# A change to a kernel

A Trainium2 kernel in Tile for eight cores. Each change is traced through the code before it is run; then its result is given, and at the end why.

## The inputs

From the reference program:

~~~python
D_MODEL = 1024
BATCH = 1
SEQ = 1024
DEPTH = 1
N_HEADS = 8
QK_NOPE_DIM = 64
QK_ROPE_DIM = 32
QK_DIM = QK_NOPE_DIM + QK_ROPE_DIM
V_DIM = 64
Q_LORA = 256
KV_LORA = 256
ROPE_THETA = 10000.0
Q_BLOCK = 128
F_GROUPS = 4
F_GROUP_DIM = 128
F_DIM = F_GROUPS * F_GROUP_DIM
N_BRANCH = 2
IN_DIM = Q_LORA + KV_LORA + QK_ROPE_DIM + F_DIM + N_BRANCH * D_MODEL
SPLITS = (Q_LORA, Q_LORA + KV_LORA, Q_LORA + KV_LORA + QK_ROPE_DIM, Q_LORA + KV_LORA + QK_ROPE_DIM + F_DIM)
PEER_HEADS = 8
PEER_NKEYS = 128
PEER_EXPERTS = PEER_NKEYS * PEER_NKEYS
PEER_QDIM = 256
PEER_HALF = PEER_QDIM // 2
PEER_TOPK = 16
PEER_CHUNK = 128
DN_ALPHA = (2.0 * DEPTH) ** 0.25
DN_BETA = (8.0 * DEPTH) ** -0.25
LN_EPS = 1e-5
RMS_EPS = 1e-6
kernel_name = "hybrid_mla_fnet_peer_deepnorm_encoder"
_drawn_inputs = setup_float32
def setup_float32(seed: int = 0) -> dict:
    key = jax.random.key(0)
    ks = jax.random.split(key, 24)
    f32 = jnp.float32
    def nrm(k, shape, scale):
        return jax.random.normal(k, shape, f32) * scale
    L = DEPTH
    return {
        'x': nrm(ks[0], (BATCH, SEQ, D_MODEL), 1.0),
        'ln0_g': 1.0 + nrm(ks[1], (D_MODEL,), 0.02),
        'ln0_b': nrm(ks[2], (D_MODEL,), 0.02),
        'w_in': nrm(ks[3], (L, D_MODEL, IN_DIM), D_MODEL ** -0.5),
        'b_in': nrm(ks[4], (L, IN_DIM), 0.02),
        'q_norm_g': 1.0 + nrm(ks[5], (L, Q_LORA), 0.02),
        'kv_norm_g': 1.0 + nrm(ks[6], (L, KV_LORA), 0.02),
        'w_uq': nrm(ks[7], (L, Q_LORA, N_HEADS * QK_DIM), Q_LORA ** -0.5),
        'w_uk': nrm(ks[8], (L, KV_LORA, N_HEADS * QK_NOPE_DIM), KV_LORA ** -0.5),
        'w_uv': nrm(ks[9], (L, KV_LORA, N_HEADS * V_DIM), DN_BETA * KV_LORA ** -0.5),
        'w_o_attn': nrm(ks[10], (L, N_HEADS * V_DIM, D_MODEL), (N_HEADS * V_DIM) ** -0.5),
        'w_fourier': nrm(ks[11], (L, F_DIM, D_MODEL), DN_BETA * F_DIM ** -0.5),
        'w_out': nrm(ks[12], (L, D_MODEL, D_MODEL), DN_BETA * D_MODEL ** -0.5),
        'b_out': nrm(ks[13], (L, D_MODEL), 0.02),
        'ln1_g': 1.0 + nrm(ks[14], (L, D_MODEL), 0.02),
        'ln1_b': nrm(ks[15], (L, D_MODEL), 0.02),
        'peer_w_q': nrm(ks[16], (L, D_MODEL, PEER_HEADS * PEER_QDIM), D_MODEL ** -0.5),
        'peer_keys': nrm(ks[17], (L, PEER_HEADS, 2, PEER_NKEYS, PEER_HALF), PEER_HALF ** -0.5),
        'peer_w_u': nrm(ks[18], (L, PEER_EXPERTS, D_MODEL), D_MODEL ** -0.5),
        'peer_w_v': nrm(ks[19], (L, PEER_EXPERTS, D_MODEL), DN_BETA),
        'ln2_g': 1.0 + nrm(ks[20], (L, D_MODEL), 0.02),
        'ln2_b': nrm(ks[21], (L, D_MODEL), 0.02),
    }
def setup_float32(seed=0):
    import zlib
    import numpy as np
    out = dict(_drawn_inputs(seed))
    spreads = {}
    factors = {'b_in': 3.416, 'q_norm_g': 8.0, 'kv_norm_g': 8.0, 'ln2_g': 2.958, 'ln2_b': 2.748}
    for name, (base, spread) in spreads.items():
        noise = np.random.default_rng([zlib.crc32(name.encode()), seed]).standard_normal(out[name].shape)
        drawn = base * np.exp(spread * noise) if base else spread * noise
        out[name] = __import__('jax').numpy.asarray(drawn.astype(out[name].dtype))
    for name, factor in factors.items():
        out[name] = (out[name] * factor).astype(out[name].dtype)
    return out
def setup_inputs():
    return {k: jnp.asarray(v).astype(jnp.bfloat16) for k, v in setup_float32(0).items()}
~~~

## The kernel

This version passes the check below. Parts that the changes do not touch are left out, as marked.

~~~python
import math
import ml_dtypes
import numpy as np
import concourse.bass as bass
import concourse.tile as tile
from concourse import mybir
from concourse.kernels.custom_comms.mesh import (
    tile_mesh_allgather_device,
    tile_mesh_alltoall_device,
    tile_mesh_reducescatter_device,
)
BF = mybir.dt.bfloat16
F32 = mybir.dt.float32
HF = mybir.dt.float16
I32 = mybir.dt.int32
ALU = mybir.AluOpType
ACT = mybir.ActivationFunctionType
AX = mybir.AxisListType
GROUPS = [list(range(8))]
WORLD = ("core_a", "core_b", "hbm")
ALPHA = 2.0 ** 0.25
LN_EPS = 1e-5
RMS_EPS = 1e-6
PAIRS = [(i, j) for i in range(16) for j in range(16) if (i + 1) * (j + 1) <= 16]
NC_ = len(PAIRS)
def input_shard_spec():
    return {
        "x": (None, WORLD, None),
        "peer_w_q": (None, None, WORLD),
        "peer_keys": (None, WORLD, None, None, None),
        "peer_w_u": (None, WORLD, None),
        "peer_w_v": (None, WORLD, None),
    }
def _tables():
    s = np.arange(512)
    out = np.zeros((8, 128, 4, 2, 2, 64), np.float32)
    for r in range(8):
        for e in range(2):
            j = 128 * r + 2 * np.arange(64) + e
            ang = 2 * np.pi * ((s[:, None] * j[None, :]) % 1024) / 1024.0
            out[r, :, :, e, 0] = np.cos(ang).reshape(4, 128, 64).transpose(1, 0, 2)
            out[r, :, :, e, 1] = np.sin(ang).reshape(4, 128, 64).transpose(1, 0, 2)
    dft_s = out.reshape(8 * 128, 4 * 256).astype(np.float16)
    d = np.arange(128)
    ang = 2 * np.pi * ((d[:, None] * d[None, :]) % 128) / 128.0
    sc = 1.0 / math.sqrt(1024 * 128)
    small = np.zeros((128, 7, 128), np.float32)
    small[:, 0] = np.eye(128)
    small[:, 1] = np.cos(ang) * sc
    small[:, 2] = -np.sin(ang) * sc
    small[:, 3:5] = np.repeat(np.arange(16), 16).reshape(1, 2, 128)
    small[:, 5:7] = np.repeat(np.arange(128), 2).reshape(1, 2, 128)
    small = small.reshape(128, 896).astype(np.float16)
    pos = np.arange(1024, dtype=np.float32)
    inv = 1.0 / (10000.0 ** (np.arange(0, 32, 2, dtype=np.float32) / 32))
    a = (pos[:, None] * inv[None, :].astype(np.float32)).astype(np.float32)
    rope = np.concatenate([np.cos(a), np.cos(a), -np.sin(a), np.sin(a)], axis=1).astype(np.float32)
    ints = np.zeros((128, 128 + NC_), np.int32)
    ints[:, :128] = np.arange(128)
    ints[:, 128:] = [i * 16 + j for i, j in PAIRS]
    return dft_s, small, rope, ints
def kernel(tc, ins, outs):
    nc = tc.nc
    out = outs[0]
    dft_s, small, rope, ints = _tables()
    t_dft = nc.inline_tensor(dft_s, name="tab_dft")
    t_small = nc.inline_tensor(small, name="tab_small")
    t_rope = nc.inline_tensor(rope, name="tab_rope")
    t_oct = nc.inline_tensor(np.kron(np.eye(16), np.full((8, 8), 0.125)).astype(np.float32), name="tab_oct")
    t_perm = nc.inline_tensor(np.eye(128)[:, [16 * q + p for p in range(16) for q in range(8)]].astype(ml_dtypes.bfloat16), name="tab_perm")
    t_ints = nc.inline_tensor(ints, name="tab_ints")
    pid = nc.sync.partition_id()
    V, S, G, T = nc.vector, nc.scalar, nc.gpsimd, nc.tensor
    def rowb(name):
        ap = ins[name]
        ap = ap[0, :] if len(ap.shape) == 2 else ap[:]
        return ap.partition_broadcast(128)
    def after(dma, first):
        tc.add_manual_dep(dma.ins, first.ins.name,
                          mybir.DependencyInfo(mybir.DependencyClass.Sync, mybir.DependencyReason.DATA), reason="issue order")
    with (
        tc.sbuf_pool(name="per", bufs=1) as per,
        tc.psum_pool(name="ps", bufs=1) as psp,
    ):
        def one(name):
            return psp.tile([128, 512], F32, name=name, tag="one", bufs=8)
        def oneh(name, dt=HF):
            return psp.tile([128, 1024], dt, name=name, tag="one", bufs=8)
        early_cm = tc.sbuf_pool(name="early", bufs=1)
        early = early_cm.__enter__()
        x_sb = early.tile([128, 1024], BF, name="x_sb", tag="x_sb")
        for n in range(2):
            (nc.scalar if n else nc.sync).dma_start(x_sb[:, 512 * n:512 * n + 512], ins["x"][0, :, 512 * n:512 * n + 512])
        gb8 = early.tile([16, 128], BF, name="gb8")
        for i, name in enumerate(("ln0_g", "ln0_b")):
            nc.scalar.dma_start(gb8[8 * i:8 * i + 8], ins[name][:].rearrange("(k p) -> k p", k=8))
        rows2 = early.tile([128, 2, 1024], BF, name="rows2")
        brow = early.tile([1, 1024], BF, name="brow")
        b_in = early.tile([1, 3104], BF, name="b_in")
        qrow = early.tile([1, 512], BF, name="qrow")
        def row(dst, name, q=nc.scalar):
            ap = ins[name]
            q.dma_start(dst, ap[:, :] if len(ap.shape) == 2 else ap[:].unsqueeze(0))
        row(b_in[:], "b_in")
        row(qrow[:, 256:512], "kv_norm_g")
        zt = early.tile([128, 512], HF, name="zt")
# ... lines 107 to 111 left out
        csm = per.tile([128, 7, 128], HF, name="csm")
        nc.sync.dma_start(csm[:, 0:3], t_small[:, 0:384].rearrange("p (a b) -> p a b", a=3))
        ident = csm[:, 0, :]
        wa = early.tile([128, 8, 544], BF, name="wa", tag="RA", bufs=1)
        wz = early.tile([128, 8, 512], BF, name="wz", tag="RZ", bufs=1)
        nc.sync.dma_start(wa[:, :, 256:544], w_in[:, :, 256:544])
        nc.sync.dma_start(wa[:, :, 0:256], w_in[:, :, 0:256])
        w_ukv = early.tile([128, 2, 2, 512], BF, name="w_ukv", tag="w_ukv")
        w_uk, w_uv = w_ukv[:, 0], w_ukv[:, 1]
        nc.sync.dma_start(w_uk, ins["w_uk"][0].rearrange("(k p) c -> p k c", p=128))
        row(qrow[:, 0:256], "q_norm_g", nc.sync)
        rp = early.tile([128, 64], F32, name="rp")
        nc.sync.dma_start(rp[:], t_rope[bass.ds(pid * 128, 128), :])
        nc.sync.dma_start(w_uv, ins["w_uv"][0].rearrange("(k p) c -> p k c", p=128))
        w_uq = early.tile([128, 2, 768], BF, name="w_uq")
        nc.sync.dma_start(w_uq[:], ins["w_uq"][0].rearrange("(k p) c -> p k c", p=128))
        nc.sync.dma_start(wz[:], w_in[:, :, 544:1056])
        wg = [per.tile([128, 4, 2048], BF, name=f"wg{i}", tag=f"W1{i}") for i in range(2)]
        row(brow[:], "b_out", nc.sync)
        identb = per.tile([128, 128], BF, name="identb")
        G.tensor_copy(identb[:], ident)
        b16 = early.tile([16, 128], BF, name="b16")
        b_ap = ins["b_in"]
        b_ap = b_ap[0, :] if len(b_ap.shape) == 2 else b_ap[:]
        nc.sync.dma_start(b16[:], b_ap[1056:3104].rearrange("(k p) -> k p", p=128))
        nc.sync.dma_start(wg[0][:, :, 1024:1280], w_in[:, 0:4, 2080:2336])
        small_rest = t_small[:, 384:].rearrange("p (a b) -> p a b", a=4)
        ones_row = per.tile([1, 128], BF, name="ones_row")
        V.memset(ones_row[:], 1.0)
        twos_row = per.tile([1, 128], HF, name="twos_row")
        V.memset(twos_row[:], 2.0 / ALPHA)
        first = early.tile([128, 128], BF, name="first")
        V.memset(first[:], 0.0)
        V.memset(first[0:1, :], 1.0)
        neghalf = per.tile([128, 1], F32, name="neghalf")
        V.memset(neghalf[:], -0.5)
        epst = per.tile([128, 1], F32, name="epst")
        V.memset(epst[:], LN_EPS)
        krp = early.tile([128, 128], HF, name="krp", tag="krp")
        G.memset(krp[:], 0.0)
        G.memset(krp[:, 96:97], 1.0)
        send_v = early.tile([128, 8, 65], HF, name="send_v")
        G.memset(send_v[:, :, 64:65], 1.0)
        def rstd_of(pool, var_ap, eps, name, mul=None):
            t1 = pool.tile([128, 1], F32, name=name + "_v", bufs=1)
            if mul is None:
                V.tensor_scalar(t1[:], var_ap, eps, None, ALU.add)
            else:
                V.tensor_scalar(t1[:], var_ap, mul, eps, ALU.mult, ALU.add)
            t2 = pool.tile([128, 1], F32, name=name + "_r", bufs=1)
            G.tensor_tensor(t2[:], t1[:], neghalf[:], ALU.pow)
            return t2
        def norm_stats(pool, src, name, p=slice(0, 128)):
            st = pool.tile([128, 2, 6], F32, name=name + "_st", bufs=1)
            V.bn_stats(st[p, 0, :], src[p, 0:512])
            V.bn_stats(st[p, 1, :], src[p, 512:1024])
            mv = pool.tile([128, 2], F32, name=name + "_mv", bufs=1)
            V.bn_aggr(mv[p], st[p].rearrange("p a b -> p (a b)"))
            return mv
        def warm_up(n):
            w = one("warm")
            for _ in range(n):
                T.matmul(w[:], zt[:, 0:128], zt[:], start=True, stop=True)
        order_cm = tc.manual_schedule(engines={mybir.EngineType.PE, mybir.EngineType.DVE, mybir.EngineType.Activation})
        order_cm.__enter__()
        def fourth(ap, n, l):
            return ap[:, n * 512:(n + 1) * 512].rearrange("t (p l) -> t l p", l=4)[:, l]
        ones = early.tile([128, 128], HF, name="ones")
        G.memset(ones[:], 1.0)
        dg0 = early.tile([128, 5, 128], HF, name="dg0", tag="xn")
        warm_up(9)
        warm_up(2)
        mv0 = norm_stats(early, x_sb, "ln0")
        rs0 = rstd_of(early, mv0[:, 1:2], LN_EPS, "ln0")
        nm0 = early.tile([128, 1], F32, name="nm0")
        V.tensor_scalar(nm0[:], mv0[:, 0:1], -1.0, None, ALU.mult)
        V.tensor_scalar(dg0[:, 0], ident, rs0[:], None, ALU.mult)
        V.tensor_scalar(dg0[:, 1], ident, nm0[:], rs0[:], ALU.mult, ALU.mult)
        hT = early.tile([128, 8, 128], HF, name="hT", tag="hT")
        pts = [one("hT_ps") for _ in range(2)]
        gbp = one("gbp")
        gbT = early.tile([128, 16], F32, name="gbT")
        for n in range(2):
            for j in range(4):
                k = 4 * n + j
                T.matmul(pts[n][:, j * 128:(j + 1) * 128], x_sb[:, k * 128:(k + 1) * 128], dg0[:, 0], start=True, stop=False)
                T.matmul(pts[n][:, j * 128:(j + 1) * 128], ones[:], dg0[:, 1], start=False, stop=True)
            if n == 0:
                T.matmul(gbp[:, 0:16], gb8[:], ident[0:16, 0:16], start=True, stop=True)
                V.tensor_copy(gbT[:], gbp[:, 0:16])
        for j in range(4):
            for n in range(2):
                k = 4 * n + j
                src = pts[n][:, j * 128:(j + 1) * 128]
                if n:
                    V.tensor_scalar(hT[:, k, :], src, gbT[:, k:k + 1], gbT[:, 8 + k:9 + k], ALU.mult, ALU.add)
                else:
                    S.activation(hT[:, k, :], src, ACT.Identity, bias=gbT[:, 8 + k:9 + k], scale=gbT[:, k:k + 1])
        warm_up(1)
        id2 = early.tile([128, 128], HF, name="id2")
        G.tensor_tensor(id2[:], ident, ident, ALU.add)
        def proj_steps(ps, w, c0, n, b0_, cuts):
            T.matmul(ps, ones_row[:], b_in[:, b0_:b0_ + n], start=True, stop=False)
            for k in (0, 4, 1, 5, 2, 6, 3, 7):
                T.matmul(ps, hT[:, k, :], w[:, k, c0:c0 + n], start=False, stop=(k == 7))
                if k in cuts:
                    yield
            yield
        def proj(ps, w, c0, n, b0_):
            next(proj_steps(ps, w, c0, n, b0_, ()))
        send_k = early.tile([128, 8, 128], HF, name="send_k")
        KT = early.tile([128, 8, 1024], HF, name="KT")
        p_kv = one("p_kv")
        proj(p_kv[:, 0:288], wa, 256, 288, 256)
        p_qg = one("p_qg")
        T.matmul(p_qg[:], ones_row[:], qrow[:], start=True, stop=True)
        qg = early.tile([128, 512], BF, name="qg")
        ss = early.tile([128, 2], F32, name="ss")
        sq = early.tile([128, 256], F32, name="sq", bufs=2)
        S.activation(sq[:], p_kv[:, 0:256], ACT.Square, accum_out=ss[:, 1:2])
        S.copy(qg[:], p_qg[:])
        kr = early.tile([128, 32], F32, name="kr")
        V.tensor_copy(kr[:], p_kv[:, 256:288])
        ka = early.tile([128, 32], F32, name="ka")
        kb = early.tile([128, 32], F32, name="kb")
        V.tensor_tensor(ka[:], kr[:], rp[:, 0:32], ALU.mult)
        V.tensor_tensor(kb[:, 0:16], kr[:, 16:32], rp[:, 32:48], ALU.mult)
        rkv = rstd_of(early, ss[:, 1:2], RMS_EPS, "rkv", mul=1.0 / 256)
        V.tensor_tensor(kb[:, 16:32], kr[:, 0:16], rp[:, 48:64], ALU.mult)
        V.tensor_tensor(krp[:, 64:96], ka[:], kb[:], ALU.add)
        p_cq = one("p_cq")
        proj(p_cq[:, 0:256], wa, 0, 256, 0)
        cn = early.tile([128, 512], HF, name="cn")
        V.scalar_tensor_tensor(cn[:, 256:512], p_kv[:, 0:256], rkv[:], qg[:, 256:512], ALU.mult, ALU.mult)
        ptk_ = oneh("krT_ps")
        T.transpose(ptk_[:, 0:128], krp[:], ident)
        krs = early.tile([128, 128], HF, name="krs")
        S.copy(krs[64:128], ptk_[64:128, 0:128])
        krA = early.tile([128, 8, 128], HF, name="krA")
        tile_mesh_allgather_device(tc, krA[64:97], krs[64:97], "R p f -> S p R f", replica_groups=GROUPS, stream="kr")
        def shared_keys(h, copy):
            copy(KT[64:97, :, h * 128:(h + 1) * 128], krA[64:97])
        sq2 = early.tile([128, 256], F32, name="sq", bufs=2)
        S.activation(sq2[:], p_cq[:, 0:256], ACT.Square, accum_out=ss[:, 0:1])
        g1 = early.tile([128, 1024], BF, name="g1", tag="g01")
        b1 = early.tile([128, 1024], BF, name="b1", tag="b01")
        def spread_row(i, n):
            pgb = one("pgb")
            T.matmul(pgb[:], first[:], rows2[:, i, n * 512:(n + 1) * 512], start=True, stop=True)
            return (g1, b1)[i][:, n * 512:(n + 1) * 512], pgb
        spread = [spread_row(0, 0), spread_row(0, 1)]
        pt = oneh("cT_ps")
        T.transpose(pt[:, 0:128], cn[:, 256:384], ident)
        T.transpose(pt[:, 128:256], cn[:, 384:512], ident)
        cT = early.tile([128, 2, 128], HF, name="cT")
        V.tensor_copy(cT[:].rearrange("p a b -> p (a b)"), pt[:, 0:256])
        for dst, ps in spread:
            S.copy(dst, ps[:])
        spread = [spread_row(1, 0), spread_row(1, 1)]
        rq = rstd_of(early, ss[:, 0:1], RMS_EPS, "rq", mul=1.0 / 256)
        V.scalar_tensor_tensor(cn[:, 0:256], p_cq[:, 0:256], rq[:], qg[:, 0:256], ALU.mult, ALU.mult)
        rpq = early.tile([128, 64], F32, name="rpq")
        G.tensor_scalar(rpq[:], rp[:], 96.0 ** -0.5, None, ALU.mult)
        ptc = oneh("ptc")
        cqT = early.tile([128, 2, 128], HF, name="cqT")
        for i in range(2):
            pk = one("pk")
            for h in range(4):
                for k in range(2):
                    T.matmul(pk[0:64, h * 128:(h + 1) * 128], w_uk[:, k, (4 * i + h) * 64:(4 * i + h + 1) * 64], cT[:, k, :], start=(k == 0), stop=(k == 1))
            if i == 0:
                S.copy(spread[0][0], spread[0][1][:])
            kcopy = S.copy(send_k[0:64, 4 * i:4 * i + 4, :].rearrange("p a b -> p (a b)"), pk[0:64, 0:512])
            tile_mesh_allgather_device(tc, KT[0:64, :, 512 * i:512 * i + 512], send_k[0:64, 4 * i:4 * i + 4].rearrange("p a b -> p (a b)"), "R p f -> S p R f", replica_groups=GROUPS, stream=f"k{i}")
        S.copy(spread[1][0], spread[1][1][:])
        after(nc.sync.dma_start(wg[1][:, :, 1024:1280], w_in[:, 4:8, 2080:2336]), kcopy)
        for i in range(2):
            after(nc.sync.dma_start(wg[i][:, :, 1280:1536], w_in[:, 4 * i:4 * i + 4, 2336:2592]), kcopy)
        T.transpose(ptc[:, 0:128], cn[:, 0:128], ident)
        T.transpose(ptc[:, 128:256], cn[:, 128:256], ident)
        V.tensor_copy(cqT[:].rearrange("p a b -> p (a b)"), ptc[:, 0:256])
        pv = one("pv")
        for k in range(2):
            T.matmul(pv[:], cT[:, k, :], w_uv[:, k, :], start=(k == 0), stop=(k == 1))
        qa = early.tile([128, 8, 97], HF, name="qa")
        q1 = early.tile([128, 8, 32], F32, name="q1")
        q2 = early.tile([128, 8, 32], F32, name="q2")
        QT = early.tile([97, 8, 128], HF, name="QT")
        heads = w_uq[:].rearrange("p k (h f) -> p k h f", h=8)
        p_qr = one("p_qr")
        for k in range(2):
            T.matmul(p_qr[:, 0:256], cqT[:, k, :], heads[:, k, :, 64:96], start=(k == 0), stop=(k == 1))
        qr = p_qr[:, 0:256].rearrange("p (h f) -> p h f", h=8)
        p_qn = one("p_qn")
        for k in range(2):
            T.matmul(p_qn[:], cqT[:, k, :], heads[:, k, :, 0:64], start=(k == 0), stop=(k == 1))
        S.activation(qa[:, :, 0:64], p_qn[:].rearrange("p (h f) -> p h f", h=8), ACT.Copy, scale=96.0 ** -0.5)
        for i in range(2):
            hs = slice(4 * i, 4 * i + 4)
            V.tensor_tensor(q1[:, hs], qr[:, hs], rpq[:, 0:32].unsqueeze(1).broadcast_to([128, 4, 32]), ALU.mult)
            V.tensor_tensor(q2[:, hs, 0:16], qr[:, hs, 16:32], rpq[:, 32:48].unsqueeze(1).broadcast_to([128, 4, 16]), ALU.mult)
            V.tensor_tensor(q2[:, hs, 16:32], qr[:, hs, 0:16], rpq[:, 48:64].unsqueeze(1).broadcast_to([128, 4, 16]), ALU.mult)
            V.tensor_tensor(qa[:, hs, 64:96], q1[:, hs], q2[:, hs], ALU.add)
        for h in range(3):
            shared_keys(h, V.tensor_copy)
# ... lines 317 to 320 left out
        bg = early.tile([128, 16], F32, name="bg")
        V.tensor_scalar(bg[:], bgp[:, 0:16], 0.5, None, ALU.mult)
        p_z = one("p_z")
        z_steps = proj_steps(p_z[:], wz, 0, 512, 544, (1, 6))
        def turn_queries(i):
            ptq = oneh("ptq")
            for h in range(4):
                T.transpose(ptq[0:96, h * 128:(h + 1) * 128], qa[:, 4 * i + h, 0:96], ident)
            S.copy(QT[0:96, 4 * i:4 * i + 4].rearrange("p a b -> p (a b)"), ptq[0:96, 0:512])
        QT2 = early.tile([97, 8, 128], HF, name="QT2", tag="x_sb")
        oT_in = early.tile([128, 8, 64], HF, name="oT_in")
        mx = early.tile([128, 8, 2], F32, name="mx")
        dft = early.tile([128, 4, 2, 128], HF, name="dft", tag="dft")
        gt = early.tile([128, 2048], HF, name="gt")
        def pass_a(h):
            first = None
            for n in range(2):
                pa = one("pa")
                mm = T.matmul(pa[:], QT[0:96, h, :], KT[0:96, 4 * n:4 * n + 4, h * 128:(h + 1) * 128], start=True, stop=True)
                first = first or mm
                V.tensor_reduce(mx[:, h, n:n + 1], pa[:], axis=AX.X, op=ALU.max, negate=True)
            V.tensor_tensor(qa[:, h, 96:97], mx[:, h, 0:1], mx[:, h, 1:2], ALU.min)
            return first
        def turn_q(h):
            ptq2 = oneh("ptq2")
            T.transpose(ptq2[0:97, 0:128], qa[:, h, :], ident)
            S.copy(QT2[:, h, :], ptq2[0:97, 0:128])
        PTs = {}
        def pass_b(h):
            PT = early.tile([128, 1024], HF, name="PT", tag="PT", bufs=3)
            PTs[h] = PT
            for n in range(2):
                pb = one("pb")
                for r in range(4):
                    T.matmul(pb[:, r * 128:(r + 1) * 128], KT[0:97, 4 * n + r, h * 128:(h + 1) * 128], QT2[:, h, :], start=True, stop=True)
                S.activation(PT[:, n * 512:(n + 1) * 512], pb[:], ACT.Exp)
        def values(h):
            for r in range(8):
                T.matmul(pos[h // 4][:, (h % 4) * 65:(h % 4) * 65 + 65], PTs[h][:, r * 128:(r + 1) * 128], Vt[:, r, h * 65:(h + 1) * 65], start=(r == 0), stop=(r == 7))
        def gate_steps(n):
            for j in range(4):
                c = 4 * n + j
                pg = one("pg")
                cols = pg[:, 0:128]
                for k in range(8):
                    T.matmul(cols, wg[k // 4][:, k % 4, c * 128:(c + 1) * 128], hT[:, k, :], start=(k == 0), stop=(k == 7))
                yield S.activation(gt[:, c * 128:(c + 1) * 128], cols, ACT.Tanh, bias=bg[:, c:c + 1], scale=0.5)
        def gate(n):
            for act in gate_steps(n):
                pass
            return act
# ... lines 372 to 374 left out
        Vt = early.tile([128, 8, 520], HF, name="Vt", tag="RA", bufs=1)
# ... lines 376 to 381 left out
        zs = early.tile([128, 512], HF, name="zs")
        zcopy = S.copy(zs[:], p_z[:])
        evz = early.tile([128, 8, 512], HF, name="evz", tag="RZ", bufs=1)
# ... lines 385 to 392 left out
        turn_q(1)
        pos = [one("po0"), None]
        rc = early.tile([128, 2, 4], F32, name="rc")
        oT = early.tile([128, 4, 128], HF, name="oT")
        def finish_o(i):
            po4 = pos[i][:, 0:260].rearrange("p (h v) -> p h v", h=4)
            V.reciprocal(rc[:, i, :].unsqueeze(2), po4[:, :, 64:65])
            V.tensor_tensor(oT_in[:, 4 * i:4 * i + 4, :], po4[:, :, 0:64], rc[:, i, :].unsqueeze(2).broadcast_to([128, 4, 64]), ALU.mult)
        def turn_o(i):
            pto = oneh("pto")
            of = oT_in[:, 4 * i:4 * i + 4, :].rearrange("p h v -> p (h v)")
            for k in range(2):
                T.transpose(pto[:, k * 128:(k + 1) * 128], of[:, k * 128:(k + 1) * 128], ident)
            V.tensor_scalar(oT[:, 2 * i:2 * i + 2].rearrange("p a b -> p (a b)"), pto[:, 0:256], 1.0 / ALPHA, None, ALU.mult)
        def load(dst, src, h):
            after(nc.sync.dma_start(dst, src), firsts[h])
        for h in range(8):
# ... lines 410 to 412 left out
            if h == 1:
                for n, i, h0 in ((3, 1, 3), (0, 0, 4), (0, 1, 4), (1, 0, 4), (1, 1, 4)):
                    load(wg[i][:, :, n * 512:(n + 1) * 512], w_in[:, 4 * i:4 * i + 4, 1056 + n * 512:1568 + n * 512], h0)
                wo = per.tile([128, 16, 1024], BF, name="wo", tag="W2")
# ... lines 417 to 420 left out
                keys = per.tile([128, 2, 128], BF, name="keys")
                wq = per.tile([128, 8, 256], BF, name="wq")
# ... lines 423 to 435 left out
            if h == 6:
                zd = early.tile([128, 4, 512], HF, name="zd", tag="w_ukv")
                V.tensor_tensor(zd[:], evz[:, 0:4], evz[:, 4:8], ALU.subtract)
                V.tensor_tensor(evz[:, 0:4], evz[:, 0:4], evz[:, 4:8], ALU.add)
            if h < 2:
                next(steps)
# ... lines 442 to 446 left out
        UV = early.tile([128, 4, 2, 128], HF, name="UV", tag="mb")
        for g in range(4):
            pu = one("pu")
            for e in range(2):
                for c in range(4):
                    T.matmul(pu[:, e * 128:(e + 1) * 128], (zd if e else evz)[:, c, g * 128:(g + 1) * 128], dft[:, c, e, :], start=(c == 0), stop=(c == 3))
            V.tensor_copy(UV[:, g].rearrange("p c (m e) -> p e c m", e=2), pu[:, 0:256].rearrange("p (e c m) -> p e c m", e=2, c=2))
            if g == 2:
# ... lines 455 to 458 left out
        yT = early.tile([128, 4, 128], HF, name="yT")
        py = one("py")
        for g in range(4):
            T.matmul(py[:, g * 128:(g + 1) * 128], csm[:, 1, :], UV[:, g, 0, :], start=True, stop=False)
            T.matmul(py[:, g * 128:(g + 1) * 128], csm[:, 2, :], UV[:, g, 1, :], start=False, stop=True)
        V.tensor_scalar(yT[:].rearrange("p a b -> p (a b)"), py[:], 1.0 / ALPHA, None, ALU.mult)
        next(steps1)
        gated = next(steps1)
        wu = ins["peer_w_u"][0].rearrange("(a b) d -> b a d", b=128)
        wraw = [per.tile([128, 8, 1024], BF, name=f"wraw{i}", tag=f"W1{i}") for i in range(2)]
# ... lines 469 to 471 left out
        m1 = early.tile([128, 1024], F32, name="m1", tag="f4", bufs=2)
        m2 = early.tile([128, 1024], F32, name="m2", tag="f4", bufs=2)
        mT = early.tile([128, 8, 128], HF, name="mT", tag="xn")
        keysT = per.tile([128, 2, 128], BF, name="keysT")
        for ps_name, k0, src, dst, g0 in (("pyf", 4, yT, m2, 1024), ("pya", 0, oT, m1, 0)):
            for n in range(2):
                sl = slice(n * 512, (n + 1) * 512)
                ps = one(ps_name)
                for j in range(4):
                    c = 4 * n + j
                    for k in range(4):
                        T.matmul(ps[:, j * 128:(j + 1) * 128], wo[:, k0 + k, c * 128:(c + 1) * 128], src[:, k, :], start=(k == 0), stop=(k == 3))
                V.scalar_tensor_tensor(dst[:, sl], gt[:, g0 + n * 512:g0 + n * 512 + 512], 1.0, ps[:], ALU.add, ALU.mult)
                if k0 == 0:
                    V.tensor_tensor(mT[:, 4 * n:4 * n + 4].rearrange("p a b -> p (a b)"), m1[:, sl], m2[:, sl], ALU.add)
        pr = [(one("pr0"), slice(0, 512)), (one("pr1"), slice(512, 768)), (one("pr2"), slice(768, 1024))]
        def mix(i, k0, k1):
            ps, sl = pr[i]
            for k in range(k0, k1):
                T.matmul(ps[:, 0:sl.stop - sl.start], mT[:, k, :], wo[:, 8 + k, sl], start=False, stop=(k == 7))
        st1 = early.tile([128, 3, 6], F32, name="st1")
        def residual(i):
            ps, sl = pr[i]
            V.bn_stats(st1[:, i, :], ps[:, 0:sl.stop - sl.start])
        for ps, sl in pr:
            T.matmul(ps[:, 0:sl.stop - sl.start], twos_row[:], brow[:, sl], start=True, stop=False)
# ... lines 498 to 508 left out
        wuT = per.tile([128, 16, 8, 128], BF, name="wuT", tag="W2")
        turned = {}
        def turn_wu(a):
            ptw = turned[a] = oneh("ptw", BF)
            for k in range(8):
                T.transpose(ptw[:, k * 128:(k + 1) * 128], fourth(wraw[0][:, a, :], k // 4, k % 4), identb[:])
        def keep_wu(a, copy):
            copy(wuT[:, a].rearrange("p k b -> p (k b)"), turned[a][:])
        mv1 = early.tile([128, 2], F32, name="mv1")
        V.bn_aggr(mv1[:], st1[:].rearrange("p a b -> p (a b)"))
        rs1 = rstd_of(early, mv1[:, 1:2], LN_EPS * 4 / ALPHA ** 2, "ln1")
        t1 = early.tile([128, 1024], HF, name="t1", tag="PT", bufs=3)
        dg = early.tile([128, 128], HF, name="dg", tag="krp")
        h1_b = per.tile([128, 1024], HF, name="h1_b")
        KS = ((0, 2), (2, 4), (4, 8))
        h1T = [per.tile([128, k1 - k0, 128], HF, name=f"h1T{g}") for g, (k0, k1) in enumerate(KS)]
        XT = [per.tile([128, 8, k1 - k0, 128], HF, name=f"XT{g}") for g, (k0, k1) in enumerate(KS)]
        def block(k):
            g = 0 if k < 2 else 1 if k < 4 else 2
            return XT[g][:, :, k - KS[g][0], :]
        for a in range(3):
            turn_wu(a)
        keep_wu(0, S.copy)
        for i, (ps, cs) in enumerate(pr):
            V.scalar_tensor_tensor(t1[:, cs], ps[:, 0:cs.stop - cs.start], mv1[:, 0:1], g1[:, cs], ALU.subtract, ALU.mult)
            if i == 0:
                V.tensor_scalar(dg[:], ident, rs1[:], None, ALU.mult)
        for n in range(2):
            pts = []
            for g in range(2 * n, n + 2):
                k0, k1 = KS[g]
                pts.append(one("h1T_ps"))
                for k in range(k0, k1):
                    ps = pts[-1][:, (k - k0) * 128:(k - k0 + 1) * 128]
                    T.matmul(ps, fourth(b1, n, k % 4), first[:], start=True, stop=False)
                    T.matmul(ps, fourth(t1, n, k % 4), dg[:], start=False, stop=True)
            for g in range(2 * n, n + 2):
                k0, k1 = KS[g]
                (V.tensor_copy if g else S.copy)(h1T[g][:].rearrange("p a b -> p (a b)"), pts[g - 2 * n][:, 0:(k1 - k0) * 128])
                tile_mesh_allgather_device(tc, XT[g][:].rearrange("p r k t -> p r (k t)"), h1T[g][:].rearrange("p k t -> p (k t)"),
                                           "R p f -> S p R f", replica_groups=GROUPS, stream=f"x{g}")
# ... lines 550 to 552 left out
        for a in range(2, 6):
            if a > 4:
                turn_wu(a)
            keep_wu(a, S.copy if a % 2 else V.tensor_copy)
        V.scalar_tensor_tensor(h1_b[:], t1[:], rs1[:], b1[:], ALU.mult, ALU.add)
        order_cm.__exit__(None, None, None)
        early_cm.__exit__(None, None, None)
        router_order = tc.manual_schedule(engines={mybir.EngineType.PE, mybir.EngineType.DVE, mybir.EngineType.Activation})
        router_order.__enter__()
        late_cm = tc.sbuf_pool(name="late", bufs=1, reuse_waits="tile")
        late = late_cm.__enter__()
        cint = late.tile([128, 128 + NC_], I32, name="cint")
        qT = late.tile([128, 2, 1024], HF, name="qT", tag="gr0")
# ... lines 566 to 584 left out
        def load_blocks(raw, a0, n_a, first):
            blocks = raw.rearrange("p a d -> p (a d)").rearrange("p (m n f) -> p m n f", n=2, f=128)
            for n in range(2):
                for q in range(4):
                    dma = nc.sync.dma_start(blocks[32 * q:32 * q + 32, :, n, :], wub[n, q, :, 4 * a0:4 * (a0 + n_a)])
                    if first is not None:
                        after(dma, first)
        def shuffle_wu(a, raw):
            for m in range(4):
                V.transpose(wuT[:, a, :, 32 * m:32 * m + 32],
                            raw[:, 256 * m:256 * m + 256].rearrange("p (n i l) -> p n l i", n=2, l=4))
# ... lines 596 to 601 left out
        hg = late.tile([128, 16, 8, 8, 16], BF, name="hg", tag="hg")
        def product_steps(i0, i1):
            for i in range(i0, i1):
                a, n = divmod(i, 2)
                ph = one("ph")
                for k in range(8):
                    T.matmul(ph[:], wuT[:, a, k, :], block(k)[:, :, 64 * n:64 * n + 64], start=(k == 0), stop=(k == 7))
                    if k < 7:
                        yield
                S.activation(hg[:, a, 4 * n:4 * n + 4].rearrange("p q r t -> p r q t"), ph[:].rearrange("p (r q t) -> p r q t", r=8, q=4), ACT.Gelu)
                yield
        def products(i0, i1):
            for _ in product_steps(i0, i1):
                pass
        steps0 = product_steps(0, 4)
        sp = late.tile([128, 16, 128], F32, name="sp", tag="sp")
# ... lines 618 to 627 left out
        sv = late.tile([128, 8, 2, 16], F32, name="sv")
        def top16(pairs):
            for o, i, _ in pairs:
                V.max(o[:, 0:8], i)
            for o, i, w in pairs:
                V.match_replace(w, o[:, 0:8], i, -3.0e38)
            for o, _, w in pairs:
                V.max(o[:, 8:16], w)
        for h in range(8):
            top16([(sv[:, h, c, :], sp[:, 2 * h + c, :], late.tile([128, 128], F32, name="sp2", bufs=2)[:]) for c in range(2)])
        si_i = late.tile([128, 256], I32, name="si_i")
        V.tensor_scalar(si_i[:], sv[:].rearrange("p a b c -> p (a b c)").bitcast(I32), 127, None, ALU.bitwise_and)
        si2 = late.tile([128, 2, 8, 16, 2], HF, name="si2")
        for j in range(2):
            V.tensor_copy(si2[:, :, :, :, j], si_i[:].rearrange("p (h c i) -> p c h i", h=8, c=2))
        cand = late.tile([128, 8, NC_], F32, name="cand")
        o = 0
        for i0, i1 in ((0, 1), (1, 2), (2, 3), (3, 4), (4, 5), (5, 8), (8, 16)):
            n, w = i1 - i0, 16 // (i0 + 1)
            V.tensor_tensor(cand[:, :, o:o + n * w].rearrange("p h (a b) -> p h a b", a=n),
                            sv[:, :, 0, i0:i1].unsqueeze(3).broadcast_to([128, 8, n, w]),
                            sv[:, :, 1, 0:w].unsqueeze(2).broadcast_to([128, 8, n, w]), ALU.add)
            o += n * w
        V.scalar_tensor_tensor(cand[:].bitcast(I32), cand[:].bitcast(I32), -256,
                               cint[:, 128:].unsqueeze(1).broadcast_to([128, 8, NC_]), ALU.bitwise_and, ALU.bitwise_or)
        cv = late.tile([128, 8, 16], F32, name="cv")
        for h in range(0, 8, 2):
            top16([(cv[:, h + i, :], cand[:, h + i, :], late.tile([128, NC_], F32, name="cd2", bufs=2)[:]) for i in range(2)])
        dv = late.tile([128, 8, 16], F32, name="dv")
# ... lines 657 to 660 left out
        ex = late.tile([128, 8, 16], F32, name="ex")
        S.activation(ex[:], dv[:], ACT.Exp)
        ij = late.tile([128, 2, 8, 16], I32, name="ij")
        cvi = cv[:].bitcast(I32)
        V.tensor_scalar(ij[:, 0], cvi, 4, 15, ALU.logical_shift_right, ALU.bitwise_and)
        V.tensor_scalar(ij[:, 1], cvi, 15, None, ALU.bitwise_and)
        ijf = late.tile([128, 2, 8, 16], HF, name="ijf")
        V.tensor_copy(ijf[:], ij[:])
        route = late.tile([128, 8, 3, 16], HF, name="route")
        io16 = csm[:, 3:5, :].rearrange("p a b -> p (a b)").rearrange("p (i k) -> p i k", i=16).unsqueeze(1).broadcast_to([128, 8, 16, 16])
        for c in range(2):
            eq = late.tile([128, 8, 16, 16], HF, name="eq", tag="gr1")
# ... lines 673 to 675 left out
            for w in (8, 4, 2):
                V.tensor_tensor(eq[:, :, 0:w, :], eq[:, :, 0:w, :], eq[:, :, w:2 * w, :], ALU.add)
            V.tensor_tensor(route[:, :, c, :], eq[:, :, 0, :], eq[:, :, 1, :], ALU.add)
        wlast = late.tile([128, 2, 1024], BF, name="wlast", tag="gr1")
        load_blocks(wlast[:], 14, 2, None)
        sm = late.tile([128, 8], F32, name="sm")
        V.reduce_sum(sm[:], ex[:], axis=AX.X)
        rsm = late.tile([128, 8], F32, name="rsm")
        V.reciprocal(rsm[:], sm[:])
        V.tensor_tensor(route[:, :, 2, :], ex[:], rsm[:].unsqueeze(2).broadcast_to([128, 8, 16]), ALU.mult)
        rin = late.tile([128, 8, 3, 16], HF, name="rin")
# ... lines 687 to 693 left out
        rch = late.tile([128, 3, 8, 16], HF, name="rch")
        V.tensor_copy(rch[:], rin[:].rearrange("p r c k -> p c r k"))
        rT = late.tile([128, 3, 128], HF, name="rT")
# ... lines 697 to 704 left out
        LR = {}
        def hot(c, t0):
            return rT[:, c, t0:t0 + 8].rearrange("p (t j) -> p t j", j=2).unsqueeze(2).broadcast_to([128, 4, 128, 2])
        def onehots(v):
            L = late.tile([128, 4, 128, 2], HF, name="L", tag="L", bufs=2)
            R = late.tile([128, 4, 128, 2], HF, name="R", tag="R", bufs=2)
            V.tensor_tensor(L[:], iota2, hot(1, v * 8), ALU.is_equal)
            V.tensor_tensor(R[:], iota2, hot(0, v * 8), ALU.is_equal)
            LR[v] = (L, R)
            return V.tensor_tensor(R[:], R[:], hot(2, v * 8), ALU.mult)
        def gate_group(u):
            q, uu = divmod(u, 4)
            if uu == 0:
                gsl.append(late.tile([128, 8, 16, 16], BF, name="gs", tag="gs", bufs=2))
            L, R = LR[u // 2]
# ... lines 720 to 725 left out
            if uu == 3:
                if q % 4 == 0:
                    grt.append(late.tile([128, 4, 8, 16, 16], BF, name=f"gr{q // 4}", tag=f"gr{q // 4}"))
# ... lines 729 to 731 left out
        wv = [per.tile([128, 8, 1024], BF, name=f"wv{i}", tag=f"W1{i}") for i in range(2)]
# ... lines 733 to 735 left out
        def weigh(p, a):
            hv = hg[:, a:a + 8, p]
            V.tensor_tensor(hv, hv, gr[p][:, :, a:a + 8, :].rearrange("p r a t -> p a r t"), ALU.mult)
# ... lines 739 to 742 left out
        for v in range(16):
            if v:
                for _ in range(7 + v % 2 if v < 15 else 12):
                    next(steps)
            gate_group(2 * v)
# ... lines 748 to 752 left out
            if v in (1, 3, 5, 7, 9):
                a = 11 + v // 2
                shuffle_wu(a, wlast[:, a - 14] if a > 13 else wraw[1][:, a - 8])
            if v > 13:
                weigh(v - 14, 0)
        ysum = [late.tile([128, 1024], BF, name=f"ysum{i}") for i in range(2)]
        ysq6 = late.tile([128, 128], BF, name="ysq6")
        ysq7 = late.tile([128, 8, 128], BF, name="ysq7", tag="R", bufs=2)
        o_b = late.tile([128, 1024], BF, name="o_b")
        gb2 = late.tile([128, 2, 1024], BF, name="gb2", tag="sp")
        after(nc.sync.dma_start(gb2[:, 0], rowb("ln2_g")), whole_xt[2])
        after(nc.sync.dma_start(gb2[:, 1], rowb("ln2_b")), whole_xt[2])
        gbq = late.tile([128, 2, 128], BF, name="gbq")
        for i, name in enumerate(("ln2_g", "ln2_b")):
            after(nc.sync.dma_start(gbq[:, i, :], ins[name][0].rearrange("(q f) -> q f", q=8).unsqueeze(0).broadcast_to([16, 8, 128])), whole_xt[2])
        h1q = late.tile([128, 2, 128], HF, name="h1q")
        for i in range(2):
            after(nc.sync.dma_start(h1q[:, i, :], h1_b[96 + 16 * i:112 + 16 * i, :].rearrange("p (q f) -> p q f", q=8)), whole_xt[2])
        octs = late.tile([128, 128], F32, name="octs")
        after(nc.sync.dma_start(octs[:], t_oct[:, :]), whole_xt[2])
        perm = late.tile([128, 128], BF, name="perm")
        after(nc.sync.dma_start(perm[:], t_perm[:, :]), whole_xt[2])
        r2 = late.tile([128, 1024], F32, name="r2", tag="gs", bufs=2)
        t2 = late.tile([128, 1024], F32, name="t2", tag="gs", bufs=2)
        def finish(i):
            p = (slice(0, 64), slice(64, 96))[i]
            V.scalar_tensor_tensor(r2[p], h1_b[p], ALPHA, ysum[i][p], ALU.mult, ALU.add)
            mv2 = norm_stats(late, r2, f"ln2{i}", p)
            sd = late.tile([128, 1], F32, name=f"sd{i}")
            S.activation(sd[p], mv2[p, 1:2], ACT.Sqrt, bias=epst[p])
            rs2 = late.tile([128, 1], F32, name=f"rs2{i}")
            V.reciprocal(rs2[p], sd[p])
            V.scalar_tensor_tensor(t2[p], r2[p], mv2[p, 0:1], gb2[p, 0], ALU.subtract, ALU.mult)
            V.scalar_tensor_tensor(o_b[p], t2[p], rs2[p], gb2[p, 1], ALU.mult, ALU.add)
            oall = late.tile([128, 8, 1024], BF, name="oall1", tag="gr0") if i else per.tile([128, 8, 1024], BF, name="oall0", tag="W2")
            tile_mesh_allgather_device(tc, oall[p], o_b[p], "R p f -> S p R f", replica_groups=GROUPS)
            if i:
                return oall
            nc.sync.dma_start(out[0].rearrange("(r p) f -> p r f", p=128)[p], oall[p])
        def finish_eighths(i):
            rq = late.tile([128, 128], F32, name=f"rq{i}")
            if i:
                part = one("part")
                for r in range(8):
                    T.matmul(part[:, 0:128], perm[:], ysq7[:, r, :], start=(r == 0), stop=(r == 7))
                V.scalar_tensor_tensor(rq[:], h1q[:, i, :], ALPHA, part[:, 0:128], ALU.mult, ALU.add)
            else:
                V.scalar_tensor_tensor(rq[:], h1q[:, i, :], ALPHA, ysq6[:], ALU.mult, ALU.add)
            stq = late.tile([128, 6], F32, name=f"stq{i}")
            V.bn_stats(stq[:], rq[:])
            mq = late.tile([128, 2], F32, name=f"mq{i}")
            V.bn_aggr(mq[:], stq[:])
            V.scalar_tensor_tensor(mq[:, 1:2], mq[:, 0:1], mq[:, 0:1], mq[:, 1:2], ALU.mult, ALU.add)
            pm = one("pm")
            T.matmul(pm[:, 0:2], octs[:], mq[:], start=True, stop=True)
            ms = pm
            tq = late.tile([128, 128], F32, name=f"tq{i}")
            nv = late.tile([128, 1], F32, name=f"nv{i}")
            V.tensor_scalar(nv[:], ms[:, 0:1], ms[:, 0:1], ms[:, 1:2], ALU.mult, ALU.subtract)
            sq_ = late.tile([128, 1], F32, name=f"sq_{i}")
            S.activation(sq_[:], nv[:], ACT.Sqrt, bias=epst[:], scale=-1.0)
            V.scalar_tensor_tensor(tq[:], rq[:], ms[:, 0:1], gbq[:, 0, :], ALU.subtract, ALU.mult)
            rr = late.tile([128, 1], F32, name=f"rr{i}")
            V.reciprocal(rr[:], sq_[:])
            oq = late.tile([128, 128], BF, name=f"oq{i}")
            V.scalar_tensor_tensor(oq[:], tq[:], rr[:], gbq[:, 1, :], ALU.mult, ALU.add)
            if i:
                rows = late.tile([16, 8, 1024], BF, name="rows", tag="gr1")
                tile_mesh_allgather_device(tc, rows[:], oq[:], "R (p q) f -> S p R (q f)", {"q": 8}, replica_groups=GROUPS, stream="o1")
                for q, queue in enumerate((nc.sync, nc.scalar)):
                    queue.dma_start(out[0].rearrange("(r p) f -> p r f", p=128)[112 + 8 * q:120 + 8 * q], rows[8 * q:8 * q + 8])
            else:
                tile_mesh_allgather_device(tc, oall8[:], oq[:], "R p f -> S p R f", replica_groups=GROUPS, stream="o0")
        oall8 = late.tile([128, 8, 128], BF, name="oall8", tag="L", bufs=2)
        weigh(0, 8)
        for p in range(8):
            if p + 1 < 8:
                weigh(p + 1, 8)
            if p + 2 < 8:
                weigh(p + 2, 0)
            yy = [one("yy0"), one("yy1")] if p < 7 else None
            ysrc = late.tile([128, 1024], BF, name="ysrc", tag="ysrc", bufs=2)
            if p < 7:
                for a in range(16):
                    for n in range(2):
                        T.matmul(yy[n][:], hg[:, a, p].rearrange("p r t -> p (r t)"), wv[a // 8][:, a % 8, n * 512:(n + 1) * 512], start=(a == 0), stop=(a == 15))
                for n in range(2):
                    S.copy(ysrc[:, n * 512:(n + 1) * 512], yy[n][:])
            else:
                for i, (c0, c1) in enumerate(((0, 512), (512, 768), (768, 896), (896, 1024))):
                    yp = one("yp")
                    for a in range(16):
                        if i == 1 and a == 12:
                            finish_eighths(0)
                        T.matmul(yp[:, 0:c1 - c0], hg[:, a, p].rearrange("p r t -> p (r t)"), wv[a // 8][:, a % 8, c0:c1], start=(a == 0), stop=(a == 15))
                    ycopy = (S.copy if i < 2 else V.tensor_copy)(ysrc[:, c0:c1], yp[:, 0:c1 - c0])
                    if i == 2:
                        tile_mesh_alltoall_device(tc, ysq7[0:112], ysrc[:, 0:896], "R (S p) (q f) -> S (q p) R f", {"q": 7}, replica_groups=GROUPS, stream="last")
            if p < 6:
                tile_mesh_reducescatter_device(tc, ysum[p // 4][16 * p:16 * p + 16, :], ysrc[:], "R (S p) f -> S p f", replica_groups=GROUPS)
            elif p == 6:
                tile_mesh_reducescatter_device(tc, ysq6[:], ysrc[:], "R (S p) (q f) -> S (p q) f", {"q": 8}, replica_groups=GROUPS)
            else:
                tile_mesh_alltoall_device(tc, ysq7[112:128], ysrc[:, 896:1024], "R (S p) f -> S p R f", replica_groups=GROUPS, stream="end")
            if p == 4:
# ... lines 858 to 863 left out
        finish_eighths(1)
        router_order.__exit__(None, None, None)
        late_cm.__exit__(None, None, None)
~~~

## The check

Each version is built for the chip and then run in the instruction-level simulator with its race detector on. The run must end, and the outputs must be finite and agree with the reference within bounds. A version can fail by a data race, a semaphore race, a deadlock, NaN or inf, wrong values, a read of memory that it has not written, or a refusal by the build. The simulator fills memory that was never written with NaN and refuses most reads of bytes that still belong to an earlier tile. Tile gives a tile its slot at its first write; tiles of one tag take their slots in the order in which the code first writes them, while other ready work may be reordered; a deadlock over slots is found when the kernel is built.

## Change 1, to the kernel above

~~~diff
--- before.py
+++ after.py
@@ -152,14 +152,9 @@
         G.memset(krp[:, 96:97], 1.0)
         send_v = early.tile([128, 8, 65], HF, name="send_v")
         G.memset(send_v[:, :, 64:65], 1.0)
-        def rstd_of(pool, var_ap, eps, name, mul=None):
-            t1 = pool.tile([128, 1], F32, name=name + "_v", bufs=1)
-            if mul is None:
-                V.tensor_scalar(t1[:], var_ap, eps, None, ALU.add)
-            else:
-                V.tensor_scalar(t1[:], var_ap, mul, eps, ALU.mult, ALU.add)
+        def rstd_of(pool, var_ap, eps, name):
             t2 = pool.tile([128, 1], F32, name=name + "_r", bufs=1)
-            G.tensor_tensor(t2[:], t1[:], neghalf[:], ALU.pow)
+            G.tensor_scalar(t2[:], var_ap, eps, -0.5, ALU.add, ALU.pow)
             return t2
         def norm_stats(pool, src, name, p=slice(0, 128)):
             st = pool.tile([128, 2, 6], F32, name=name + "_st", bufs=1)
@@ -228,7 +223,7 @@
         qg = early.tile([128, 512], BF, name="qg")
         ss = early.tile([128, 2], F32, name="ss")
         sq = early.tile([128, 256], F32, name="sq", bufs=2)
-        S.activation(sq[:], p_kv[:, 0:256], ACT.Square, accum_out=ss[:, 1:2])
+        S.activation(sq[:], p_kv[:, 0:256], ACT.Square, scale=0.0625, accum_out=ss[:, 1:2])
         S.copy(qg[:], p_qg[:])
         kr = early.tile([128, 32], F32, name="kr")
         V.tensor_copy(kr[:], p_kv[:, 256:288])
@@ -236,7 +231,7 @@
         kb = early.tile([128, 32], F32, name="kb")
         V.tensor_tensor(ka[:], kr[:], rp[:, 0:32], ALU.mult)
         V.tensor_tensor(kb[:, 0:16], kr[:, 16:32], rp[:, 32:48], ALU.mult)
-        rkv = rstd_of(early, ss[:, 1:2], RMS_EPS, "rkv", mul=1.0 / 256)
+        rkv = rstd_of(early, ss[:, 1:2], RMS_EPS, "rkv")
         V.tensor_tensor(kb[:, 16:32], kr[:, 0:16], rp[:, 48:64], ALU.mult)
         V.tensor_tensor(krp[:, 64:96], ka[:], kb[:], ALU.add)
         p_cq = one("p_cq")
@@ -252,7 +247,7 @@
         def shared_keys(h, copy):
             copy(KT[64:97, :, h * 128:(h + 1) * 128], krA[64:97])
         sq2 = early.tile([128, 256], F32, name="sq", bufs=2)
-        S.activation(sq2[:], p_cq[:, 0:256], ACT.Square, accum_out=ss[:, 0:1])
+        S.activation(sq2[:], p_cq[:, 0:256], ACT.Square, scale=0.0625, accum_out=ss[:, 0:1])
         g1 = early.tile([128, 1024], BF, name="g1", tag="g01")
         b1 = early.tile([128, 1024], BF, name="b1", tag="b01")
         def spread_row(i, n):
@@ -268,7 +263,7 @@
         for dst, ps in spread:
             S.copy(dst, ps[:])
         spread = [spread_row(1, 0), spread_row(1, 1)]
-        rq = rstd_of(early, ss[:, 0:1], RMS_EPS, "rq", mul=1.0 / 256)
+        rq = rstd_of(early, ss[:, 0:1], RMS_EPS, "rq")
         V.scalar_tensor_tensor(cn[:, 0:256], p_cq[:, 0:256], rq[:], qg[:, 0:256], ALU.mult, ALU.mult)
         rpq = early.tile([128, 64], F32, name="rpq")
         G.tensor_scalar(rpq[:], rp[:], 96.0 ** -0.5, None, ALU.mult)
~~~

### Trace

1. The diff by hunk.
 - Hunk 1: `rstd_of` loses the parameter `mul` and the tile `t1` (tag `name + "_v"`). It also loses a VectorE `tensor_scalar` and the GpSimd `tensor_tensor` with `neghalf`. One `G.tensor_scalar(t2[:], var_ap, eps, -0.5, ALU.add, ALU.pow)` replaces them, writing `t2` (tag `name + "_r"`, [128, 1] F32).
 - Hunk 2: the `ACT.Square` over `p_kv[:, 0:256]` gains `scale=0.0625`, with its accumulator in `ss[:, 1:2]`.
 - Hunk 3: the `rkv` call drops `mul=1.0 / 256`.
 - Hunk 4: the `ACT.Square` over `p_cq[:, 0:256]` gains `scale=0.0625`, with its accumulator in `ss[:, 0:1]`.
 - Hunk 5: the `rq` call drops `mul=1.0 / 256`.
 No PSUM tile, DMA, collective or explicit semaphore is altered.

2. Callers of the new signature. The printed calls are these four:
 - `rstd_of(early, mv0[:, 1:2], LN_EPS, "ln0")`
 - `rstd_of(early, ss[:, 1:2], RMS_EPS, "rkv")`
 - `rstd_of(early, ss[:, 0:1], RMS_EPS, "rq")`
 - `rstd_of(early, mv1[:, 1:2], LN_EPS * 4 / ALPHA ** 2, "ln1")`
 Would any still pass `mul`? The two that did are the ones edited. The other two use four positional arguments, which fit `(pool, var_ap, eps, name)`. `finish` and `finish_eighths` compute their own `Sqrt` and reciprocal. The left-out lines cannot be checked for a further call.

3. Arithmetic of the two RMS norms. Old: `ss = sum(x*x)`, then `ss * (1/256) + 1e-6`, then power -0.5. New: the Trainium skill's ScalarE pages give ACTIVATE as `func(scale * in + bias)`, with the accumulator adding the fp32 results along the free dimension. Each element is therefore (0.0625 x)^2 = x^2 / 256, since 0.0625 * 0.0625 = 0.00390625 = 1/256 exactly. The row covers 256 columns, so `ss` holds the mean square directly. The power-of-two factor adds no rounding in the normal range. Then (ss + 1e-6)^-0.5 is the same value as before. Could another reader expect the unscaled sum or the unscaled squares? `ss` is read in print only by the two `rstd_of` calls. `sq` and `sq2` are written as the main output of the activation and read by no printed line. Both columns changed scale together with their consumers, so no half-edited pair is left.

4. Arithmetic of the two layer norms. Old, with `mul` None: `t1 = var + eps`, then `t1 ^ -0.5`, because `neghalf` was filled by `V.memset(neghalf[:], -0.5)`. New: op0 add with `eps`, op1 pow with -0.5. Is the operand order of pow reversed? The two-op form elsewhere, `V.tensor_scalar(nv[:], ms[:, 0:1], ms[:, 0:1], ms[:, 1:2], ALU.mult, ALU.subtract)`, computes mean*mean minus the second moment, that is, tensor result on the left and scalar on the right. The activation after it uses `scale=-1.0` to turn this into a positive variance, which confirms that order. So pow takes (var + eps) as base and -0.5 as exponent. The base is positive: a variance from `bn_aggr` plus 1e-5, or a mean square plus 1e-6. For `ln1`, eps is 4e-5 / 1.414, about 2.8e-5, also positive. NaN from a negative base does not arise.

5. Legality of the new GpSimd instruction. GpSimd cannot touch PSUM. Does any `var_ap` lie there? `mv0` comes from `norm_stats(early, ...)`, `ss` is `early.tile([128, 2], F32, ...)`, and `mv1` is `early.tile([128, 2], F32, ...)`: all SBUF, as is `t2`. The input is a [128, 1] column with step 2 between partitions' row elements and only one element per partition, starting at byte 0 or 4, aligned for F32. The kernel already issues `G.tensor_scalar(rpq[:], rp[:], 96.0 ** -0.5, None, ALU.mult)`, so the instruction exists on this engine, and pow was already used there through `tensor_tensor`. What is new is the pair add, pow with two immediates. The Trainium skill does not say which ALU operations this form accepts on GpSimd. No printed rule forbids it, so this remains a small open risk of a refusal.

6. Legality of `scale=0.0625`. The activation reads PSUM and writes an F32 SBUF tile, with an immediate scale. The kernel has the same immediate on a PSUM source in `S.activation(qa[:, :, 0:64], ..., ACT.Copy, scale=96.0 ** -0.5)`. Together with `accum_out` the skill's table page states that bias, scale and the accumulator work whichever table is read. That closes.

7. Ordering of `rkv` after the VectorE step is gone. The writer is `S.activation(sq[:], p_kv[:, 0:256], ...)` on ScalarE; the reader of `ss[:, 1:2]` is now GpSimd. Formerly VectorE read it and GpSimd read `t1`. Does the new cross-engine read have a wait? All accesses go through tiles, with `var_ap` as the input operand and `ss` as the accumulator output, so Tile records the read after write and puts a semaphore on the ScalarE instruction. Then `V.scalar_tensor_tensor(cn[:, 256:512], p_kv[:, 0:256], rkv[:], ...)` waits on GpSimd as it did before.

8. Waits that went with the removed VectorE instruction. The old `t1` step made VectorE wait for ScalarE's `sq` and for `bn_aggr`. Was any later access relying on that? `V.scalar_tensor_tensor` reads the bank of `p_kv`, which ScalarE also read in `sq`; two engines on one bank would collide. Its operand `rkv` comes from GpSimd, which waits for that activation, and Tile also serializes same-bank pairs of two engines itself. The same holds for `p_cq`: `cn[:, 0:256]` needs `rq`, which needs the second activation. For `ln0`, `nm0` reads `mv0[:, 0:1]` on VectorE behind `bn_aggr` with its own dependency, and `dg0[:, 0]` reads `rs0`. None of these lost its ordering.

9. Write after read on `ss`. ScalarE later writes `ss[:, 0:1]` while GpSimd may still be reading `ss[:, 1:2]`. The bytes differ (4 to 7 against 0 to 3 per partition), so no race; if the tracker were coarser, ScalarE would only wait for `rkv`.

10. Cycle check under `manual_schedule`, which fixes TensorE, VectorE and ScalarE. `rkv` on GpSimd needs only the `sq` activation, earlier in ScalarE's order. VectorE's wait on `rkv` sits after the `krp` add. In GpSimd's queue the compute neighbours are `id2` (needs `ident`), `rkv`, `rq`, then `rpq` (needs `rp`). `rq` needs `sq2`, which needs `p_cq` from `proj`. `proj` needs `hT`, not `cn`. If GpSimd were to take `rq` before `rkv`, `sq2` stands behind `krs`, which needs `krp` on VectorE; that add comes before VectorE's wait on `rkv`. The chain still drains.

11. Slots. Four [128, 1] tiles disappear and none is added; `t2` keeps its tags with distinct names `ln0_r`, `rkv_r`, `rq_r`, `ln1_r`, each written once. `neghalf` is written and no longer read in print, which leaves an idle memset and no unwritten read. `gate_group` is partly left out and is not touched.

12. Weighing. No fault was followed to a failure. The riskiest new access is GpSimd's read of `ss[:, 1:2]` straight from ScalarE's accumulator output; it is closed by `accum_out=ss[:, 1:2]` on a tracked tile. The remaining doubt is acceptance of add then pow with immediates on GpSimd. The forecast is a pass with values equal to the earlier ones up to rounding.

Verdict before the run: it passes the check (chance of passing: 91 in 100).

### Result

The version was refused by the build.

~~~text
AssertionError: tensor_scalar on nc.gpsimd: op0=add and op1=pow must each be one of bypass, add, subtract, mult, max, min, is_equal, is_gt, is_ge, is_le, is_lt, the Pool engine's TENSOR_SCALAR op set (neuron-cc: NCC_IXCG966 "Instruction engine check failed (Pool)"; a bit-vector op pair is a Vector-engine-only form there, NCC_IBIR766). not_equal and the bit-vector ops run on nc.vector.tensor_scalar; divide, pow, mod and abs_max on neither engine's tensor_scalar
~~~

## Trying a fix

The message refuses a `tensor_scalar` on `nc.gpsimd` with op0=add and op1=pow: pow is not in the Pool engine's op set, and neither engine's `tensor_scalar` takes it. The line the change added to `rstd_of`, `G.tensor_scalar(t2[:], var_ap, eps, -0.5, ALU.add, ALU.pow)`, has exactly that pair. All four printed callers run it, `ln0` first. Step 5 of the trace left this acceptance open as a small risk. Before the change, pow ran as `G.tensor_tensor` with `neghalf`. A repair must raise var + eps to -0.5 without pow in a `tensor_scalar`. Moving the line to VectorE would be refused too. The add can stay on GpSimd, since add is in the listed set, with pow back in the `tensor_tensor`; the scaled squares and the dropped `mul` stay.

~~~diff
--- before.py
+++ after.py
@@ -155,5 +155,7 @@
         def rstd_of(pool, var_ap, eps, name):
             t2 = pool.tile([128, 1], F32, name=name + "_r", bufs=1)
-            G.tensor_scalar(t2[:], var_ap, eps, -0.5, ALU.add, ALU.pow)
+            t1 = pool.tile([128, 1], F32, name=name + "_v", bufs=1)
+            G.tensor_scalar(t1[:], var_ap, eps, None, ALU.add)
+            G.tensor_tensor(t2[:], t1[:], neghalf[:], ALU.pow)
             return t2
         def norm_stats(pool, src, name, p=slice(0, 128)):
~~~

Both instruction forms already stood on GpSimd in the passing kernel: `rpq` uses a `tensor_scalar` with one immediate, and the old `rstd_of` used the pow `tensor_tensor`. The four `_v` tiles return to the space they had. Both steps cover the same partitions, and Tile orders the read of `t1` after its write. The squares scaled by 1/256 give the same mean. The remaining risk is GpSimd's changed order among the collectives, which adds no cyclic dependency seen in print. Chance of passing: 91 in 100.

The patched version passed the check.

The run confirms that the build accepts the add and the pow as two GpSimd instructions and that the values stay within bounds; the patched version was not run on a chip. The patch cures the fault for the check. It gives up the single fused instruction and brings back `t1` and the read of `neghalf`. It keeps the scaled squares, the dropped `mul` and the VectorE step's removal. No other printed `tensor_scalar` uses pow.

## Why change 1 failed

The deciding rule is stated by the message alone: on GpSimd each of the two operations of a `tensor_scalar` must belong to that instruction's own set, whatever another instruction form accepts. Before the change the power stood in a `tensor_tensor`, with its exponent read from the tile `neghalf`, and VectorE did the scaling and the add. No data, order or slot takes part in the refusal.

On a chip. The build refuses this version, so no program exists and nothing reaches a chip.

The trace in hindsight. Step 5 went wrong. It saw the deciding point, "What is new is the pair add, pow with two immediates", and left it as "a small open risk of a refusal". It had argued from `G.tensor_scalar(rpq[:], rp[:], 96.0 ** -0.5, None, ALU.mult)` that the instruction exists and from `tensor_tensor` that pow is accepted; neither shows pow inside `tensor_scalar`. Step 12 then forecast a pass.

The printed code held a hint, though not the rule: the passing version spent a constant tile `neghalf` and a two-tensor instruction on a constant exponent, which a `tensor_scalar` with an immediate would have made needless. No printed `tensor_scalar` used pow. The arithmetic in step 3 holds, and the patched version rests on it. Step 4's operand order for pow in a `tensor_scalar` was never run: the build refused the form, and the patch takes the power in a `tensor_tensor`, as before the change.

One loose wording: step 5 speaks of "step 2 between partitions' row elements"; two F32 elements is the length of a row of `mv0`, `ss` or `mv1`, and each operand takes one element of it. Nothing in the refusal turns on it.

To carry over. When an ALU operation moves from one instruction form to another, check it against the new form's own operation set on its engine. GpSimd accepts pow in a `tensor_tensor`, but by the message neither GpSimd nor VectorE takes it in a `tensor_scalar`.
